# A change to a kernel

A Trainium2 kernel in raw Bass. Each change is traced through the code before it is run; then its result is given, and at the end why.

## The inputs

From the reference program:

~~~python
D_MODEL = 1024
BATCH = 1
SEQ = 512
DEPTH = 1
DEC_BATCH = 8
DEC_SEQ = 4
PAST_LEN = 256
PAGE_SIZE = 128
A_HEADS = 4
A_DQK = 128
A_DV = 256
A_CHUNK = 64
B_HEADS = 16
B_KV = 4
B_REP = B_HEADS // B_KV
B_HD = 64
CMP_BLOCK = 64
SEL_BLOCK = 64
N_SEL = 16
WINDOW = 512
SEL_QBLOCK = 64
WIN_QBLOCK = 128
P_HEADS = 8
P_NKEYS = 128
P_EXPERTS = P_NKEYS * P_NKEYS
P_DKEY = 256
P_DHALF = P_DKEY // 2
P_TOPK = 16
P_TBLOCK = 256
DN_ALPHA = (2.0 * DEPTH) ** 0.25
DN_BETA = (8.0 * DEPTH) ** -0.25
LN_EPS = 1e-5
NEG = -1e30
SPLIT_SIZES = (A_HEADS * A_DQK, A_HEADS * A_DQK, A_HEADS * A_DV, A_HEADS, A_HEADS, A_HEADS * A_DV,
               B_HEADS * B_HD, 2 * B_KV * B_HD, 2 * B_KV * B_HD, 2 * B_KV * B_HD, 3 * B_HEADS)
D_IN = sum(SPLIT_SIZES)
kernel_name = "hybrid_mlstm_nsa_peer_step"
~~~

The reference program's inputs, by name, type and shape:

~~~text
x_prompt: float32 [1, 512, 1024]
x_sample: float32 [8, 4, 1024]
cache_cmp_kv: float32 [20, 128, 2, 4, 64]
cache_slc_kv: float32 [20, 128, 2, 4, 64]
cache_win_kv: float32 [8, 256, 2, 4, 64]
state_C: float32 [8, 4, 128, 256]
state_n: float32 [8, 4, 128]
state_m: float32 [8, 4]
page_table: int32 [8, 2]
w_in: float32 [1024, 5688]
b_in: float32 [5688]
norm_a_g: float32 [1024]
nsa_pe: float32 [2, 64, 64]
nsa_w_cmp: float32 [2, 64, 64, 64]
w_br_a: float32 [1024, 1024]
w_br_b: float32 [1024, 1024]
w_merge: float32 [1024, 2048]
w_out: float32 [1024, 1024]
ln1_g: float32 [1024]
ln1_b: float32 [1024]
peer_wq: float32 [1024, 2048]
peer_keys: float32 [8, 2, 128, 128]
peer_u: float32 [16384, 1024]
peer_v: float32 [16384, 1024]
ln2_g: float32 [1024]
ln2_b: float32 [1024]
~~~

## The kernel

This version passes the check below. Parts that the changes do not touch are left out, as marked.

~~~python
# ... lines 1 to 3 stand in the diff
from concourse import mybir
ALU = mybir.AluOpType
ACT = mybir.ActivationFunctionType
AX = mybir.AxisListType
F32 = mybir.dt.float32
F32R = mybir.dt.float32r
I32 = mybir.dt.int32
U32 = mybir.dt.uint32
P = 128
D = 1024
DC = D // P
TP = 512
DB, DS = 8, 4
TS = DB * DS
T = TP + TS
ND = 3
TD = ND * 128
TG = T - TD
NT = 5
ROWS = [P] * 4 + [TS]
# ... lines 24 to 27 left out
AH, DQK, DV = 4, 128, 256
BH, KV, REP, HD = 16, 4, 4, 64
CB = 64
PH, PK, TOPK = 8, 128, 16
DN_ALPHA = 2.0 ** 0.25
# ... lines 33 to 41 left out
    def add(self, k=1):
# ... lines 43 to 46 left out
class Semaphores:
    def __init__(self, nc):
        self.nc, self.made = nc, []
    def __call__(self, name):
        self.made.append(self.nc.alloc_semaphore(name))
# ... lines 52 to 96 left out
def stage_project(nc, s, io):
# ... lines 98 to 110 left out
    for name, i in TILES:
        group_at.append(ng)
        unit_at.append(nu)
        tile_at.append(nt)
# ... lines 115 to 120 left out
    for k, (name, i) in enumerate(TILES):
# ... lines 122 to 124 left out
    group_tile = [k for k, (name, i) in enumerate(TILES) for _ in range(NGR if name in ROW_BLOCKS else 1)]
    row_no = {("v", 0): 0, ("v", 1): 1, ("sv", 0): 2}
    cmp0, ig_tile, k_last = TILES.index(("cmp", 0)), TILES.index(("ig", 0)), TILES.index(("k", 3))
    sem = Semaphores(nc)
    with ExitStack() as ctx:
# ... lines 130 to 143 left out
        def wait_used(eng, g):
# ... lines 145 to 148 left out
            elif q == NGR - 1:
# ... lines 150 to 169 left out
        def _(pe):
# ... lines 171 to 177 left out
            def tile(k):
# ... lines 179 to 183 left out
                for dc in range(DC):
                    if k == 0:
                        pe.wait_ge(xl_done, dc + 1)
                    for half in range(2):
                        t0, nt = TSPLIT[half]
                        out, toks = gm[0:n, (u + half) % 6, 0:nt], slice(t0, t0 + nt)
                        hi, lo = w_hi[:, g % 2, dc * P:dc * P + n], w_lo[:, g % 3, dc * P:dc * P + n]
                        pe.matmul(out, hi, s.xTh[:, dc, toks], start=(dc == 0), stop=False)
                        pe.matmul(out, hi, s.xTl[:, dc, toks], start=False, stop=False)
                        last = pe.matmul(out, lo, s.xTh[:, dc, toks], start=False, stop=(dc == DC - 1))
                        if dc == DC - 1:
                            last.then_inc(proj_psum, 1)
            def rows_block(k):
                for q in range(NGR):
                    g = group_at[k] + q
                    pe.wait_ge(wl_done, g + 1)
                    for t in range(NT):
                        rows, u = ROWS[t], unit_at[k] + t
                        if q == 0:
                            free(u)
                        for c in range(GC):
                            toks = slice(t * P, t * P + rows)
                            out, dc = gm[0:rows, u % 6, :], GC * q + c
                            hi, lo = w_hi[:, g % 2, c * 512:(c + 1) * 512], w_lo[:, g % 3, c * 512:(c + 1) * 512]
                            pe.matmul(out, s.xTh[:, dc, toks], hi, start=(dc == 0), stop=False)
                            pe.matmul(out, s.xTh[:, dc, toks], lo, start=False, stop=False)
                            last = pe.matmul(out, s.xTl[:, dc, toks], hi, start=False, stop=(dc == DC - 1))
                        if q == NGR - 1:
                            last.then_inc(proj_psum, 1)
                        elif t == NT - 1:
# ... lines 214 to 221 left out
            def turn_keys(t):
# ... lines 223 to 225 left out
                elif t == 1:
# ... lines 227 to 232 left out
            for k, (name, i) in enumerate(TILES):
# ... lines 234 to 242 left out
        def _(dve):
            dve.memset(s.vn[:, :, :, DV:DV + 1], 1.0).then_inc(ones_set, 1)
            def low(g):
                dve.wait_ge(wh_done, g + 1)
                dve.tensor_tensor(w_lo[:, g % 3, :], w_raw[:, g % 3, :], w_hi[:, g % 2, :].bitcast(F32),
                                  ALU.subtract).then_inc(wl_done, 1)
# ... lines 249 to 254 left out
            scale = {"q": 1.0, "k": DQK ** -0.5, "bq": -HD ** -0.5}
            kdup = 0
            for k, (name, i) in enumerate(TILES):
# ... lines 258 to 261 left out
                if name == "v" or name == "sv":
                    b = row_no[name, i]
                    for t in range(NT):
                        rows = ROWS[t]
# ... lines 266 to 277 left out
                for half in range(2):
# ... lines 279 to 285 left out
                    dve.wait_ge(proj_psum, u + half + 1)
# ... lines 287 to 296 left out
                    else:
                        dst = {"q": s.qT, "k": s.kT, "bq": s.bq_new}[name]
                        dve.tensor_scalar(dst[:, i, toks], src, bcol, scale[name], ALU.add, ALU.mult).then_inc(dve_done, 1)
# ... lines 300 to 314 left out
        def _(act):
# ... lines 316 to 332 left out
            for k, (name, i) in enumerate(TILES):
# ... lines 334 to 339 left out
                if name in ACT_TILES:
# ... lines 341 to 346 left out
                    for half in range(2):
                        t0, nt = TSPLIT[half]
                        act.wait_ge(proj_psum, u + half + 1)
# ... lines 350 to 418 left out
def stage_mlstm(nc, s, io):
# ... lines 420 to 473 left out
    sem = Semaphores(nc)
    with ExitStack() as ctx:
# ... lines 476 to 493 left out
        g_sent = [sem("g_sent0"), sem("g_sent1")]
        ps = ctx.enter_context(nc.psum_tensor("ps_m", [P, 8, 512], F32))
# ... lines 496 to 500 left out
        def _(sp):
# ... lines 502 to 513 left out
            for n in range(GT):
                sp.wait_ge(g_evac, 2 * n + 2)
                sp.dma_start(io.gate_pre[n], gst[:, n % 2, :]).then_inc(g_sent[n % 2], 16)
# ... lines 517 to 524 left out
        def _(pool):
            def low(n):
                pool.wait_ge(gwh_done, n + 1)
                pool.tensor_tensor(gw_lo[:, n % 3, :, :], gw_raw[:, n % 3, :, :], gw_hi[:, n % 2, :, :].bitcast(F32),
                                   ALU.subtract).then_inc(gwl_done, 1)
            def prepare(h):
# ... lines 531 to 538 left out
                pool.tensor_tensor(kwb[:, :, :], kws[:, :].unsqueeze(1).broadcast_to([TS, DB, DQK]),
                                   s.member[:, :].unsqueeze(2).broadcast_to([TS, DB, DQK]), ALU.mult).then_inc(prep_ready, 1)
# ... lines 541 to 578 left out
            for i in range(2):
                pool.wait_ge(c_sent[i], 32)
                pool.wait_ge(g_sent[i], 16 * DC)
        @block.tensor
        def _(pe):
            def fill(key):
                for step in range(*fill_at[key]):
                    u, dc = step // 8, step % 8
                    n, half = u // 2, u % 2
# ... lines 588 to 677 left out
            for n in range(2 * NT):
                i, rows = n // 2, ROWS[n // 2]
# ... lines 680 to 693 left out
        def _(dve):
# ... lines 695 to 714 left out
            dve.tensor_tensor(abr[:, :], m0[:, :], ms[:, :, DS - 1], ALU.subtract).then_inc(m_ready, 1)
# ... lines 716 to 719 left out
            dve.tensor_tensor(wsl[:, :], an[0:TS, 4, :], ps[0:TS, 4, 20:24], ALU.subtract).then_inc(an_ready, 1)
            dve.tensor_copy(n0T[:, :, :].rearrange("p b h -> p (b h)"), ps[:, 5, TS:2 * TS]).then_inc(an_ready, 1)
            dve.wait_ge(an_ready, 2)
            for h in range(AH):
# ... lines 724 to 726 left out
                for i in range(4):
                    dve.tensor_scalar(ew[:, offs[i]:offs[i] + widths[i]], ps[:, 0, i * P:TP], an[:, i, h:h + 1], 0.0,
                                      ALU.subtract, ALU.max).then_inc(dist_ready, 1)
# ... lines 730 to 734 left out
                dve.tensor_tensor(kw[:, :, :], s.kn[:, 0:4, h * DQK:(h + 1) * DQK],
                                  wt[:, :, h:h + 1].broadcast_to([P, 4, DQK]), ALU.mult).then_inc(kw_ready, 1)
# ... lines 737 to 794 left out
            def first_head(j):
                r = ROWS[j]
                dve.tensor_scalar(normalised(j, 0), s.vn[0:r, j, 0, 0:DV], mv[0:r, 0, j, 0:1], rstd[0:r, 0, j:j + 1],
                                  ALU.subtract, ALU.mult).then_inc(norm_dve, 1)
# ... lines 799 to 803 left out
            for i in range(2):
                dve.wait_ge(g_sent[i], 16 * DC)
            for n in range(2 * NT):
                i, rows = n // 2, ROWS[n // 2]
# ... lines 808 to 814 left out
        def _(act):
# ... lines 816 to 818 left out
            def gates(key):
                for u in range(fill_at[key][0] // 8, fill_at[key][1] // 8):
                    n, half = u // 2, u % 2
                    t0, nt = TSPLIT[half]
                    act.wait_ge(g_psum, u + 1)
                    if half == 0 and n >= 2:
                        act.wait_ge(g_sent[n % 2], 16 * (n // 2))
# ... lines 826 to 829 left out
            act.activation(lfrow[:, :], lfrow[:, :], ACT.Exp, scale=-1.0).then_inc(f_log, 1)
# ... lines 831 to 843 left out
            for h in range(AH):
                for i in range(5):
                    act.wait_ge(dist_ready, 5 * h + i + 1)
                    x = ew[:, offs[i]:offs[i] + widths[i]] if i < 4 else ews[:, :]
                    act.activation(x, x, ACT.Exp, scale=-1.0).then_inc(weight_ready, 1)
# ... lines 849 to 863 left out
            for j in range(NT):
                r = ROWS[j]
                for h in range(1, AH):
                    last = act.activation(normalised(j, h), s.vn[0:r, j, h, 0:DV], ACT.Identity, bias=nbias[0:r, h, j:j + 1],
                                          scale=rstd[0:r, h, j:j + 1])
# ... lines 869 to 893 left out
    sem = Semaphores(nc)
# ... lines 895 to 899 left out
        ps = ctx.enter_context(nc.psum_tensor("ps_c", [P, 8, 512], F32))
# ... lines 901 to 981 left out
def stage_attend_prompt(nc, s, io):
# ... lines 983 to 1002 left out
    sem = Semaphores(nc)
    with ExitStack() as ctx:
# ... lines 1005 to 1011 left out
        ps = ctx.enter_context(nc.psum_tensor("ps_a", [P, 8, 512], F32))
# ... lines 1013 to 1092 left out
        def _(dve):
# ... lines 1094 to 1139 left out
            def scale(u):
# ... lines 1141 to 1158 left out
        def _(act):
            act.activation(s.gden[:, 0:4, :], s.gat[:, 0:4, :], ACT.Exp, scale=-1.0)
            act.activation(s.gden[0:TS, 4, :], s.gat[0:TS, 4, :], ACT.Exp, scale=-1.0).then_inc(gate_exp, 1)
# ... lines 1162 to 1192 left out
def stage_attend_samples(nc, s, io):
# ... lines 1194 to 1196 left out
    rows = at("kv_rows", a0 + 512, [P, 2, 2, 4, 2 * KV * HD])
# ... lines 1198 to 1213 left out
    sel = at("sel", f0, [TS, 4, BH, 8])
# ... lines 1215 to 1219 left out
    sem = Semaphores(nc)
    with ExitStack() as ctx:
# ... lines 1222 to 1227 left out
        ps = ctx.enter_context(nc.psum_tensor("ps_s", [P, 8 * 512], F32))
        block = ctx.enter_context(nc.Block())
        @block.sync
        def _(sp):
            sp.dma_start(table[:, :], io.page_table.rearrange("b n -> (b n)").unsqueeze(0)).then_inc(table_in, 16)
            sp.wait_ge(table_in, 16)
            for j in range(4):
                if j >= 2:
                    sp.wait_ge(o_psum, j - 1)
                for c in range(4):
# ... lines 1238 to 1240 left out
                    sp.dma_start(rows[:, j % 2, 0, c, :], src).then_inc(rows_in[j % 2], 16)
                src = io.cache_win_kv[2 * j:2 * j + 2].rearrange("b (c p) a g d -> p (b c) (a g d)", p=P)
                sp.dma_start(rows[:, j % 2, 1, :, :], src).then_inc(rows_in[j % 2], 16)
        @block.gpsimd
        def _(pool):
# ... lines 1246 to 1252 left out
            pool.memset(sel[:, :, :, :], 1.0).then_inc(sel_ready, 1)
# ... lines 1254 to 1322 left out
        def keys_out(eng, copy, j, parity, done):
            for m in range(8 * j + parity, 8 * (j + 1), 2):
# ... lines 1325 to 1329 left out
                copy(dst, ps[0:HD, (m % 2) * 512:(m % 2 + 1) * 512].rearrange("d (g t) -> d g t", g=KV)).then_inc(done, 1)
        @block.vector
        def _(dve):
# ... lines 1333 to 1373 left out
            for j in range(4):
# ... lines 1375 to 1377 left out
                dve.tensor_tensor_reduce(out=pcs[:, :], in0=ps[:, 7 * 512 + 384:7 * 512 + 392], in1=cbias[:, :],
                                         scale=1.0, scalar=-3e38, op0=ALU.add, op1=ALU.max, accum_out=mx[:, 0:1])
# ... lines 1380 to 1417 left out
def stage_merge(nc, s, io):
# ... lines 1419 to 1428 left out
    sem = Semaphores(nc)
    with ExitStack() as ctx:
        w_in, g_in = [[sem(f"m_w{i}_{m}") for m in range(2)] for i in range(2)], [sem("m_g0"), sem("m_g1")]
        wh_done, wl_done, yh_done, yl_done = sem("m_wh"), sem("m_wl"), sem("m_yh"), sem("m_yl")
        m_psum, g_done, p_done, m_done = sem("m_psum"), sem("m_gates"), sem("m_prods"), sem("m_done")
        ps = ctx.enter_context(nc.psum_tensor("ps_g", [P, 8, 512], F32))
# ... lines 1435 to 1448 left out
        def _(pe):
            for u in range(2 * DC):
                q, half = u // 2, u % 2
# ... lines 1452 to 1467 left out
        def _(act):
# ... lines 1469 to 1480 left out
            for q in range(DC):
# ... lines 1482 to 1485 left out
                act.activation(sg[:, q % 2, :, :], sg[:, q % 2, :, :], ACT.Sigmoid).then_inc(g_done, 1)
        @block.vector
        def _(dve):
            def low(q, m):
                dve.wait_ge(wh_done, 2 * q + m + 1)
                dve.tensor_tensor(w_lo[:, q % 2, m, :, :], w_raw[:, q % 2, m, :, :], w_hi[:, q % 2, m, :, :].bitcast(F32),
                                  ALU.subtract).then_inc(wl_done, 1)
# ... lines 1493 to 1501 left out
            for u in range(2 * DC):
                ec, half = u // 2, u % 2
                toks = slice(half * HALF, (half + 1) * HALF)
                if half == 0 and ec + 1 < DC:
                    for m in range(2):
                        low(ec + 1, m)
                dve.wait_ge(g_done, ec + 1)
# ... lines 1509 to 1519 left out
def norm_rows(dve, link, x, st, mv, rs, eps_done, sqrt_done, n, g, b, rows):
    link(dve.bn_stats(st[0:rows, 0, :], x[:, 0:512]))
    link(dve.bn_stats(st[0:rows, 1, :], x[:, 512:D]))
    link(dve.bn_aggr(mv[0:rows, :], st[0:rows, :, :].rearrange("p a b -> p (a b)")))
    dve.tensor_scalar(rs[0:rows, 0:1], mv[0:rows, 1:2], LN_EPS, None, ALU.add).then_inc(eps_done, 1)
    dve.wait_ge(sqrt_done, n + 1)
    link(dve.reciprocal(rs[0:rows, 1:2], rs[0:rows, 0:1]))
    link(dve.tensor_scalar(x, x, mv[0:rows, 0:1], rs[0:rows, 1:2], ALU.subtract, ALU.mult))
    link(dve.tensor_tensor(x, x, g[0:rows, :], ALU.mult))
    return dve.tensor_tensor(x, x, b[0:rows, :], ALU.add)
QW = 256
NQ = PH * 2
def stage_norm1(nc, s, io):
# ... lines 1533 to 1544 left out
    sem = Semaphores(nc)
    with ExitStack() as ctx:
# ... lines 1547 to 1550 left out
        ps = ctx.enter_context(nc.psum_tensor("ps_n", [P, 8, 512], F32))
# ... lines 1552 to 1605 left out
        def _(dve):
# ... lines 1607 to 1610 left out
            def low(t):
                for q in range(2):
                    n = 2 * t + q
                    dve.wait_ge(t_hi, n + 1)
                    src = ps[:, 4 + n % 4, :].rearrange("p (c t) -> p c t", c=4)[:, :, 0:ROWS[t]]
                    cs, ts = slice(4 * q, 4 * q + 4), slice(t * P, t * P + ROWS[t])
                    dve.tensor_tensor(s.hTl[:, cs, ts], src, s.hTh[:, cs, ts].bitcast(F32), ALU.subtract).then_inc(t_lo, 1)
            dve.wait_ge(gb_in, 32)
            for t in range(NT):
# ... lines 1620 to 1625 left out
                for q in range(2):
                    last = dve.scalar_tensor_tensor(out=hr[0:r, t % 2, q * 512:(q + 1) * 512],
                                                    in0=xr[0:r, t % 2, q * 512:(q + 1) * 512], scalar=DN_ALPHA,
# ... lines 1629 to 1633 left out
                if 1 <= t <= ND:
                    low(t - 1)
# ... lines 1636 to 1666 left out
TB = 64
GJ = 4
NG = PK // GJ
def stage_peer(nc, s, io):
# ... lines 1671 to 1695 left out
    UB = 4
    u_raw = at("u_raw", 41424, [P, UB, DC, P])
    u_lo = at("u_lo", 41424, [P, UB, DC, P], F32R)
    u_hi = at("u_hi", 45520, [P, UB, DC, P], F32R)
    gas = at("gelu_out", 9648, [P, 2, 2, TD])
    QD = TB // 4
    NQD = TD // 4
    NTB = TD // TB
# ... lines 1704 to 1707 left out
    GR = len(row_at)
    grow = [at(f"gathered{i}", row_at[i], [P, D]) for i in range(GR)]
# ... lines 1710 to 1713 left out
    sel = at("pick_row", 13232, [P, 64], F32R)
    wz = at("sample_w", 32560, [P, 4, 8 * 32])
    hid = at("sparse_hid", 33584, [P, TG])
    gls = at("sparse_gelu", 33744, [P, TG])
    idx = at("sparse_idx", 33904, [P, TG], U32)
# ... lines 1719 to 1733 left out
    wt = at("e_w", 38704, [P, 2, TD])
    hr = at("h2", 944, [P, 4, D])
    st = at("ln2_st", 34192, [P, 2, 6])
# ... lines 1737 to 1754 stand in the diff
    sem = Semaphores(nc)
    with ExitStack() as ctx:
        w_in, keys_in = s.wq_in, s.keys_in
        q_psum, q_done, sc_psum, sc_done, sc_free = (sem("q_psum"), sem("q_done"), sem("ksc_psum"), sem("ksc_done"),
                                                     sem("ksc_free"))
        chain, iotas = sem("q_chain"), sem("iotas")
        e_in, e_done, res_ready, r_psum, r_done = (sem("sel_ein"), sem("sel_edone"), sem("sel_res"), sem("sel_psum"),
# ... lines 1762 to 1768 stand in the diff
        idx_ready = sem("idx_ready")
        row_in = [sem(f"row_in{i}") for i in range(GR)]
        hb_in, hb_split, hb_ready, hb_psum = sem("hb_in"), sem("hb_split"), sem("hb_ready"), sem("hb_psum")
        hid_done, gls_done, wz_zero, wz_ready, sp_psum, sp_read = (sem("hid_done"), sem("gls_done"), sem("wz_zero"),
                                                                   sem("wz_ready"), sem("sp_psum"), sem("sp_read"))
# ... lines 1774 to 1779 left out
        w_mul, wh_done, vh_done, vl_done, w_done = sem("w_mul"), sem("wh_done"), sem("vh_done"), sem("vl_done"), sem("w_done")
        o_psum, y_psum, hr_in = sem("eo_psum"), sem("ey_psum"), sem("hr_in")
        eps_done, sqrt_done, y_ready, y_sent = sem("y_eps"), sem("y_sqrt"), sem("y_ready"), sem("y_sent")
# ... lines 1783 to 1790 stand in the diff
            def load_u(n):
                sp.dma_start(u_raw[:, n % UB, :, :].rearrange("p c a -> p (c a)"),
                             io.peer_uT[n].rearrange("p c a -> p (c a)")).then_inc(u_in[n % UB], 16)
# ... lines 1794 to 1798 left out
            for n in range(UB):
# ... lines 1800 to 1806 left out
            for n in range(NCH):
                if n + UB < NCH:
                    sp.wait_ge(h_psum, n + 1)
                    load_u(n + UB)
                if n % 2:
                    sp.wait_ge(gelu_done, n + 1)
# ... lines 1813 to 1815 left out
                if n == R_AT:
                    sp.wait_ge(topk_done, 1)
                    load_rows(2)
                for q in quads(n):
                    if q % QD == QD - 1:
                        b = q // QD
                        sp.wait_ge(g_done, q + 1)
                        sp.dma_start(io.gates[:, :, b * TB * GJ:(b + 1) * TB * GJ].rearrange("g p x -> p g x"),
                                     gbuf[b % 2][:, :, :, :].rearrange("p g t j -> p g (t j)")).then_inc(g_sent[b % 2], 16)
                if n == SG_AT:
# ... lines 1826 to 1829 left out
                if n == SL_AT:
                    sp.wait_ge(g_sent[0], 16 * (NTB // 2))
                    sp.wait_ge(g_sent[1], 16 * (NTB // 2))
                    sp.wait_ge(hid_done, TG)
                    sp.wait_ge(sp_psum, TS // 4)
# ... lines 1835 to 1838 left out
            sp.wait_ge(h_psum, NCH)
            for c in range(2):
                sp.wait_ge(ga_sent[c], 16 * (NCH // 4))
# ... lines 1842 to 1854 left out
            for n, t in enumerate(last_tiles):
# ... lines 1856 to 1859 left out
        def _(pool):
# ... lines 1861 to 1864 left out
            def load_v(g):
                pool.dma_start(v_raw[g % 2][:, :, :], v_v[:, g * GJ:(g + 1) * GJ, :]).then_inc(v_in[g % 2], 16)
            def gather(table, row, column, landed):
                pool.indirect_dma_start(out=row, out_offset=None, in_=table,
                                        in_offset=bass.IndirectOffsetOnAxis(ap=idx[:, column:column + 1], axis=0))\
                    .then_inc(landed, 16)
            def sparse_rows(sg):
                if sg >= 2:
                    pool.wait_ge(sv_psum, sg - 1)
# ... lines 1874 to 1902 stand in the diff
            for c in range(2):
                pool.wait_ge(ga_sent[c], 16 * (NCH // 4))
            pool.wait_ge(g_psum, NQD)
            sparse_rows(0)
            sparse_rows(1)
            for g in range(2, NG):
                pool.wait_ge(o_psum, GJ * (g - 1))
                load_v(g)
                sparse_rows(g)
        @block.tensor
        def _(pe):
# ... lines 1914 to 1920 left out
                        last = pe.matmul(ps[0:ROWS[t], 4 + n % 4, c * P:(c + 1) * P], qt[:, c, t * P:t * P + ROWS[t]],
                                         keysT[:, 4 * grp + c, :], start=True, stop=True)
                    last.then_inc(sc_psum, 1)
# ... lines 1924 to 1934 stand in the diff
                pe.wait_ge(uh_done, n + 1)
                if n < 2:
                    pe.wait_ge(q_done, 2 * NQ)
# ... lines 1938 to 1948 stand in the diff
            def turn_chosen():
                pe.wait_ge(sc_done, 4 * NT)
                for t in range(NT):
# ... lines 1952 to 1959 left out
            def gate_table(q):
                pe.wait_ge(oh_ready, q + 1)
                if q >= 2:
                    pe.wait_ge(g_done, q - 1)
                for c in range(4):
                    last = pe.matmul(ps[:, 2 + q % 2, c * P:(c + 1) * P], one_a[:, q % 2, c, :], one_b[:, q % 2, c, :],
                                     start=True, stop=True)
                last.then_inc(g_psum, 1)
# ... lines 1968 to 1979 stand in the diff
                pe.wait_ge(wzb_ready, sg + 1)
                for g in range(4):
                    pe.wait_ge(srow_in[4 * (sg % 2) + g], 16 * (sg // 2 + 1))
                for half in range(2):
                    for g in range(4):
                        last = pe.matmul(ps[32 * g:32 * g + 32, 6 + half, :], wzb[:, sg % 2, g, 31 - sg:63 - sg],
                                         srow[4 * (sg % 2) + g][:, half * 512:(half + 1) * 512], start=(sg == 0),
                                         stop=(sg == 31))
                last.then_inc(sv_psum, 1)
            def out_tile(g, c, t):
                u, ts = g % 2, slice(t * P, (t + 1) * P)
                for w, v in ((whi, v_hi), (whi, v_lo), (wlo, v_hi)):
                    for half in range(2):
                        last = pe.matmul(ps[:, 2 * t + half, :], w[u][:, c, ts], v[u][:, c, half * 512:(half + 1) * 512],
# ... lines 1994 to 1997 left out
            for x in range(NQ):
                if x % 2 == 0:
                    pe.wait_ge(w_in[(x // 2) % 3], 16 * (x // 6 + 1))
                for half in range(2):
                    u = 2 * x + half
                    if u >= 4:
                        pe.wait_ge(q_done, u - 3)
                    for dc in range(DC):
                        last = pe.matmul(ps[:, u % 4, 0:HALF], ring[:, (x // 2) % 3, dc, (x % 2) * P:(x % 2 + 1) * P],
                                         hT[:, dc, half * HALF:(half + 1) * HALF], start=(dc == 0), stop=(dc == DC - 1))
                    last.then_inc(q_psum, 1)
# ... lines 2009 to 2016 stand in the diff
                for q in quads(n):
                    gate_table(q)
                for second, i in rows[early:]:
                    if not second:
                        row_spread(i)
                    elif i % 4 == 3:
                        sample_out(i // 4)
            pe.wait_ge(g_done, NQD)
            pe.wait_ge(hid_done, TG)
            for g in range(NG):
                if g < NG - 1:
# ... lines 2028 to 2035 stand in the diff
                            last = out_tile(g, c, t)
                        last.then_inc(o_psum, 1)
                        if c == 2:
# ... lines 2039 to 2048 left out
        def _(act):
            def high(n):
                act.wait_ge(u_in[n % UB], 16 * (n // UB + 1))
                act.copy(u_hi[:, n % UB, :, :], u_raw[:, n % UB, :, :]).then_inc(uh_done, 1)
            def gelu(n):
                act.wait_ge(h_psum, n + 1)
                if n >= 4 and n % 2 == 0:
                    act.wait_ge(ga_sent[n // 2 % 2], 16 * (n // 4))
                act.activation(gas[:, n // 2 % 2, n % 2, :], ps[:, n % 2, 0:TD], ACT.Gelu).then_inc(gelu_done, 1)
            def scaled(q):
                act.wait_ge(oh_raw, q + 1)
                for c in range(4):
                    t = 4 * q + c
                    last = act.activation(one_b[:, q % 2, c, :], one_b[:, q % 2, c, :], ACT.Identity, scale=chosen[:, 0, t:t + 1])
                last.then_inc(oh_ready, 1)
            def gate_copy(q):
                b = q // QD
                act.wait_ge(g_psum, q + 1)
                if q % QD == 0 and b >= 2:
                    act.wait_ge(g_sent[b % 2], 16 * (b // 2))
                dst = gbuf[b % 2][:, :, 4 * (q % QD):4 * (q % QD) + 4, :].rearrange("p g t j -> p t g j")
                act.copy(dst, ps[:, 2 + q % 2, :].rearrange("p (t g j) -> p t g j", t=4, j=GJ)).then_inc(g_done, 1)
# ... lines 2071 to 2093 left out
            for n in range(NCH):
                if n + 2 < NCH:
                    high(n + 2)
                for q in quads(n):
                    scaled(q)
                gelu(n)
                if n == E_AT:
# ... lines 2101 to 2104 left out
                if n == R_AT:
# ... lines 2106 to 2111 left out
                for q in quads(n):
                    gate_copy(q)
                if n == HB_AT:
# ... lines 2115 to 2118 left out
                if n == SG_AT:
                    act.wait_ge(hid_done, TS)
                    act.activation(gls[:, P:TG], hid[:, P:TG], ACT.Gelu).then_inc(gls_done, 1)
                if n == W_AT - 1:
                    act.wait_ge(hid_done, TG)
                    act.activation(gls[:, 0:P], hid[:, 0:P], ACT.Gelu).then_inc(gls_done, 1)
                if W_AT <= n < W_AT + GJ:
                    v_high(0, n - W_AT)
                if W_AT + 2 <= n < W_AT + 2 + GJ:
                    if n == W_AT + 2:
                        act.wait_ge(g_psum, NQD)
                    w_high(0, n - W_AT - 2)
            act.wait_ge(eps_done, 1)
            act.activation(rs[:, 0:1], rs[:, 0:1], ACT.Sqrt).then_inc(sqrt_done, 1)
            for g in range(1, NG):
                if g == 1:
                    act.wait_ge(h_psum, NCH)
# ... lines 2136 to 2144 left out
        def _(dve):
# ... lines 2146 to 2149 left out
            def choose(h0, t, r):
                v = top1[0:r, t, 2 * h0:2 * (h0 + HC), :].rearrange("p (h c) k -> p h c k", c=2)
                first, second = v[:, :, 0, :], v[:, :, 1, :]
                dve.tensor_tensor(cand[0:r, :, 0:16], first[:, :, 0:1].broadcast_to([r, HC, 16]), second, ALU.add)
                dve.tensor_tensor(cand[0:r, :, 16:72].rearrange("p h (a b) -> p h a b", b=8),
                                  first[:, :, 1:8].unsqueeze(3).broadcast_to([r, HC, 7, 8]),
                                  second[:, :, 0:8].unsqueeze(2).broadcast_to([r, HC, 7, 8]), ALU.add)
                dve.tensor_copy(idxf[0:r, :, :, :].rearrange("p c h k -> p h c k"),
                                idx1[0:r, t, 2 * h0:2 * (h0 + HC), :].rearrange("p (h c) k -> p h c k", c=2))
                link(dve.tensor_tensor(cand[0:r, :, 72:80], first[:, :, 8:16],
                                       second[:, :, 0:1].broadcast_to([r, HC, 8]), ALU.add))
# ... lines 2161 to 2174 left out
                link(dve.tensor_tensor(oh[0:r, :, :, :], partf[0:r, :, :].unsqueeze(3).broadcast_to(full),
                                       i16[0:r, :].unsqueeze(1).unsqueeze(1).broadcast_to(full), ALU.is_equal))
                for c in range(2):
                    o = oh[0:r, c, :, :].rearrange("p (h k) n -> p h k n", h=HC)
                    num = idxf[0:r, c, :, :].unsqueeze(2).broadcast_to([r, HC, TOPK, TOPK])
# ... lines 2180 to 2183 left out
            def one_hots(q):
                if q >= 2:
                    dve.wait_ge(g_psum, q - 1)
                full = [P, 4, PK]
                for i, one in ((1, one_a), (2, one_b)):
                    last = dve.tensor_tensor(one[:, q % 2, :, :], i128[:, :].unsqueeze(1).broadcast_to(full),
                                             chosen[:, i, 4 * q:4 * q + 4].unsqueeze(2).broadcast_to(full), ALU.is_equal)
                last.then_inc(oh_raw, 1)
            def sparse_dot(i):
                k, s = row_of[0, i], token(i)
# ... lines 2194 to 2200 stand in the diff
                if c == 0:
                    dve.wait_ge(gt_in[g % 2], 16 * (g // 2 + 1))
                    dve.wait_ge(gin_in[g % 2], 16 * (g // 2 + 1))
# ... lines 2204 to 2207 left out
            def lows(g, c):
                n = GJ * g + c
                dve.wait_ge(vh_done, n + 1)
                dve.tensor_tensor(v_lo[g % 2][:, c, :], v_raw[g % 2][:, c, :], v_hi[g % 2][:, c, :].bitcast(F32),
                                  ALU.subtract).then_inc(vl_done, 1)
# ... lines 2213 to 2218 stand in the diff
                dve.tensor_copy(wzb[:, sg % 2, :, 31], wsp[:, sg:P:32]).then_inc(wzb_ready, 1)
            def norm_stats(y):
                link(dve.bn_stats(st[:, 0, :], y[:, 0:512]))
# ... lines 2222 to 2224 left out
            def norm_last(y, n):
                dve.wait_ge(sqrt_done, n)
                link(dve.reciprocal(rs[:, 1:2], rs[:, 0:1]))
                link(dve.tensor_scalar(y, y, mv[:, 0:1], rs[:, 1:2], ALU.subtract, ALU.mult))
# ... lines 2229 to 2231 left out
            for n in range(NT * NQ // 4):
# ... lines 2233 to 2241 left out
                if grp == 3:
                    dve.tensor_tensor(res[0:r, t, 0, :, :], top2[0:r, t, :, :],
                                      top2[0:r, t, :, 0:1].broadcast_to([r, PH, TOPK]), ALU.subtract).then_inc(e_in, 1)
            for t in range(NT):
# ... lines 2246 to 2251 left out
                dve.tensor_tensor(res[0:r, t, 0, :, :], res[0:r, t, 0, :, :],
                                  sums[0:r, :].unsqueeze(2).broadcast_to([r, PH, TOPK]), ALU.mult).then_inc(res_ready, 1)
            dve.memset(wz[:, :, :], 0.0).then_inc(wz_zero, 1)
# ... lines 2255 to 2257 left out
            dve.sem_inc(topk_done, 1)
            dve.wait_ge(r_done, NT)
            dve.memset(hs[:, :], 0.0).then_inc(hs_zero, 1)
            dve.scalar_tensor_tensor(out=idx[:, :], in0=chosen[:, 1, TD:T], scalar=float(PK), in1=chosen[:, 2, TD:T],
                                     op0=ALU.mult, op1=ALU.add).then_inc(idx_ready, 1)
            dve.tensor_tensor(sel[:, :], s.ident[:, 0:64], s.ident[:, 64:P], ALU.add)
            for i in range(3):
                dve.wait_ge(hb_split, i + 1)
# ... lines 2266 to 2276 stand in the diff
                                      chosen[:, 0, TP:T].rearrange("p (q g) -> p g q", g=4), ALU.mult).then_inc(wz_ready, 1)
            dve.wait_ge(sp_psum, TS // 4)
            dve.wait_ge(hid_done, TG)
# ... lines 2280 to 2286 stand in the diff
            dve.wait_ge(gls_done, 2)
            dve.tensor_tensor(wsp[:, :], gls[:, 0:P], chosen[:, 0, TD:TP], ALU.mult).then_inc(wsp_ready, 1)
            norm_stats(ys)
# ... lines 2290 to 2305 left out
            for n, t in enumerate(last_tiles):
# ... lines 2307 to 2312 left out
                for q in range(2):
                    last = dve.scalar_tensor_tensor(out=hr[:, t, q * 512:(q + 1) * 512],
                                                    in0=hr[:, t, q * 512:(q + 1) * 512], scalar=DN_ALPHA,
# ... lines 2316 to 2328 left out
def program(nc, tensors):
    io = Names()
    io.x_prompt = tensors["x_prompt"]
    io.x_sample = tensors["x_sample"]
    io.cache_slc_kv = tensors["cache_slc_kv"]
    io.cache_win_kv = tensors["cache_win_kv"]
    io.state_C = tensors["state_C"]
    io.state_n = tensors["state_n"]
    io.state_m = tensors["state_m"]
    io.page_table = tensors["page_table"]
    io.branch_tiles = tensors["branch_tiles"]
    io.merge_tiles = tensors["merge_tiles"]
    io.w_out = tensors["w_out"]
    io.ln1_g = tensors["ln1_g"]
    io.ln1_b = tensors["ln1_b"]
    io.peer_wq = tensors["peer_wq"]
    io.peer_keysT = tensors["peer_keys"]
    io.peer_u = tensors["peer_u"]
    io.peer_uT = tensors["peer_uT"]
    io.peer_v = tensors["peer_v"]
    io.ln2_g = tensors["ln2_g"]
    io.ln2_b = tensors["ln2_b"]
    io.y_prompt = tensors["y_prompt"]
    io.y_sample = tensors["y_sample"]
    io.p_C = tensors["p_C"]
    io.p_n = tensors["p_n"]
    io.p_m = tensors["p_m"]
    io.s_C = tensors["s_C"]
    io.s_n = tensors["s_n"]
    io.s_m = tensors["s_m"]
    io.x_T = tensors["x_T"]
    io.w_tiles = tensors["w_tiles"]
    io.b_cols = tensors["b_cols"]
    io.b_rows = tensors["b_rows"]
    io.g_cols = tensors["g_cols"]
    io.pe_cols = tensors["pe_cols"]
    io.w_cmp = tensors["w_cmp"]
    io.cache_cmp_T = tensors["cache_cmp_T"]
    io.cache_win_kT = tensors["cache_win_kT"]
    io.cmp_T = tensors["cmp_T"]
    io.slc_kT = tensors["slc_kT"]
    io.slc_v = tensors["slc_v"]
    io.win_kT = tensors["win_kT"]
    io.win_v = tensors["win_v"]
    io.s_win_kT = tensors["s_win_kT"]
    io.s_win_v = tensors["s_win_v"]
    s = place(nc)
    io.bq_rows = nc.dram_tensor("bq_rows", (P, BH // 2, T), F32, kind="Internal").ap()
    io.gate_pre = nc.dram_tensor("gate_pre", (2 * DC, P, T), F32, kind="Internal").ap()
    io.h_rows = nc.dram_tensor("h_rows", (T, D), F32, kind="Internal").ap()
    io.gates = nc.dram_tensor("gate_tables", (NG, P, TD * GJ), F32, kind="Internal").ap()
    io.gelus = nc.dram_tensor("hidden_gelu", (NG, P, GJ * TD), F32, kind="Internal").ap()
# ... lines 2381 to 2387 left out
def lay_projection(laid):
    w, b = laid.pop("w_in"), laid.pop("b_in")
    gate_cols = np.r_[2048:2056, 5640:5688]
    tiles, cols, rows = [], [], []
    for name, i in TILES:
        if name in ROW_BLOCKS:
            c = np.arange(1024 + 512 * i, 1536 + 512 * i) if name == "v" else np.r_[4872:5128, 5384:5640]
            rows.append(b[c])
            tiles += list(w[:, c].reshape(NGR, GC, P, 512).transpose(0, 2, 1, 3).reshape(NGR, P, GC * 512))
# ... lines 2397 to 2401 left out
        tiles.append(block.reshape(DC, P, P).transpose(1, 0, 2).reshape(P, DC * P))
        cols.append(bias)
    laid["w_tiles"] = np.stack(tiles)
    laid["b_rows"] = np.stack(rows)
    laid["b_cols"] = np.stack(cols + [np.zeros(P, np.float32)] * (40 - len(cols)), axis=1)
def kernel(**inputs):
    import concourse.bacc as bacc
    from concourse.bass_utils import run_bass_kernel_spmd
# ... lines 2410 to 2424 left out
    laid["peer_uT"] = laid["peer_u"].reshape(PK, PK, DC, P).transpose(1, 3, 2, 0)
# ... lines 2426 to 2439 left out
    rows = [a[0:TP].reshape(1, TP, 2, KV, HD) for a in (cmp, slc, win)]
    new = [a[TP:T].reshape(DB, DS, 2, KV, HD) for a in (cmp, slc)]
    return (out["y_prompt"], out["y_sample"], rows[0], rows[1], rows[2], out["p_C"], out["p_n"], out["p_m"],
            new[0], new[1], s_win, out["s_C"], out["s_n"], out["s_m"])
~~~

## The check

Each version is built for the chip and then run in the instruction-level simulator with its race detector on. The run must end, and the outputs must be finite and agree with the reference within bounds. A version can fail by a data race, a semaphore race, a deadlock, NaN or inf, wrong values, a read of memory that it has not written, or a refusal by the build. The simulator fills memory that was never written with NaN and refuses most reads of bytes that still belong to an earlier tile.

## Change 1, to the kernel above

~~~diff
--- before.py
+++ after.py
@@ -1,3 +1,4 @@
+import itertools
 from contextlib import ExitStack
 import numpy as np
 import concourse.bass as bass
@@ -1737,18 +1738,15 @@
     mv = at("ln2_mv", 34208, [P, 2])
     rs = at("ln2_rs", 34216, [P, 2])
     NCH = PK
-    E_AT, R_AT, HB_AT, G_AT, GPC = 40, 42, 44, 46, 2
-    S_AT, S_LEN, SG_AT, SL_AT = 48, 68, 68, 118
+    E_AT, R_AT, HB_AT, G_AT, G_LEN = 40, 42, 44, 46, 58
+    S_AT, S_LEN, V_AT, V_LEN, SG_AT, SL_AT = 49, 68, 106, 12, 68, 118
     W_AT = 121
-    fetch = []
-    for i in range(TG):
-        fetch.append((0, i))
-        if i >= 60 and i % 12 == 0 and i < 156:
-            fetch += [(1, i // 12 * 4 - 20 + g) for g in range(4)]
+    due = [(S_AT + i * S_LEN / TG, 0, i) for i in range(TG)] + [(V_AT + i // 4 * V_LEN / 8, 1, i) for i in range(TS)]
+    due.sort()
+    fetch = [item[1:] for item in due]
     row_of = {item: k for k, item in enumerate(fetch)}
-    def fetched(n):
-        lo, hi = (min(max((m - S_AT) * len(fetch) // S_LEN, 0), len(fetch)) for m in (n, n + 1))
-        return fetch[lo:hi]
+    def rows_due(n):
+        return [item[1:] for item in due if n <= item[0] < n + 1]
     def token(i):
         return P + i if i < TS else i - TS
     v_v = io.peer_v.rearrange("(a b) d -> a b d", a=PK)
@@ -1762,7 +1760,7 @@
                                                    sem("sel_done"))
         topk_done = sem("topk_done")
         u_in = [sem(f"u_in{i}") for i in range(UB)]
-        uh_done, ul_done, h_psum, gelu_done = sem("u_high_done"), sem("u_low_done"), sem("eh_psum"), sem("gelu_done")
+        uh_done, ul_done, ul_late, h_psum, gelu_done = sem("u_high_done"), sem("u_low_done"), sem("u_low_late"), sem("eh_psum"), sem("gelu_done")
         ga_sent = [sem("ga_sent0"), sem("ga_sent1")]
         oh_raw, oh_ready, g_psum, g_done = sem("onehots_raw"), sem("onehots"), sem("gt_psum"), sem("gt_done")
         g_sent = [sem("gt_sent0"), sem("gt_sent1")]
@@ -1783,8 +1781,8 @@
         ps = ctx.enter_context(nc.psum_tensor("ps_e", [P, 8, 512], F32))
         block = ctx.enter_context(nc.Block())
         def quads(n):
-            q0 = GPC * (n - G_AT)
-            return range(q0, q0 + GPC) if 0 <= q0 < NQD else range(0)
+            lo, hi = (min(max((m - G_AT) * NQD // G_LEN, 0), NQD) for m in (n, n + 1))
+            return range(lo, hi)
         last_tiles = (3, 0, 1, 2)
         @block.sync
         def _(sp):
@@ -1874,29 +1872,23 @@
                 for g in range(4):
                     r = 4 * (sg % 2) + g
                     gather(io.peer_v, srow[r][:, :], 32 * g + sg, srow_in[r])
-            for n in range(NCH):
+            for n in range(G_AT + 1):
                 pool.wait_ge(uh_done, n + 1)
                 pool.tensor_tensor(u_lo[:, n % UB, :, :], u_raw[:, n % UB, :, :], u_hi[:, n % UB, :, :].bitcast(F32),
                                    ALU.subtract).then_inc(ul_done, 1)
-                if n == S_AT:
-                    pool.wait_ge(idx_ready, 1)
-                    pool.wait_ge(hb_ready, 3)
-                for second, i in fetched(n):
-                    k = row_of[second, i]
-                    if k >= GR:
-                        used_by_pe, x = fetch[k - GR]
-                        if used_by_pe:
-                            pool.wait_ge(sp_psum, x // 4 + 1)
-                        else:
-                            pool.wait_ge(hid_done, x + 1)
-                    gather(io.peer_v if second else io.peer_u, grow[k % GR][:, :], token(i), row_in[k % GR])
-                if n == SL_AT - 6:
-                    pool.wait_ge(topk_done, 1)
-                    pool.wait_ge(g_sent[1], 16 * (NTB // 2))
-                    load_v(0)
-                if n == SL_AT:
-                    pool.wait_ge(g_sent[0], 16 * (NTB // 2))
-                    load_v(1)
+            pool.wait_ge(idx_ready, 1)
+            pool.wait_ge(hb_ready, 3)
+            for k, (second, i) in enumerate(fetch):
+                if k >= GR:
+                    used_by_pe, x = fetch[k - GR]
+                    if used_by_pe:
+                        pool.wait_ge(sp_psum, x // 4 + 1)
+                    else:
+                        pool.wait_ge(hid_done, x + 1)
+                gather(io.peer_v if second else io.peer_u, grow[k % GR][:, :], token(i), row_in[k % GR])
+            for g in range(2):
+                pool.wait_ge(g_sent[1 - g], 16 * (NTB // 2))
+                load_v(g)
             pool.wait_ge(h_psum, NCH)
             pool.wait_ge(hid_done, TG)
             pool.wait_ge(sp_psum, TS // 4)
@@ -1924,11 +1916,11 @@
             def row_spread(i):
                 pe.wait_ge(hb_ready, 3)
                 pe.wait_ge(r_done, NT)
-                if i:
-                    pe.wait_ge(hid_done, i)
+                if i >= 2:
+                    pe.wait_ge(hid_done, i - 1)
                 pair, j = (2, i) if i < TS else ((i - TS) // 64, (i - TS) % 64)
                 for half in range(2):
-                    last = pe.matmul(ps[:, 6 + half, :], sel[:, j:j + 1].broadcast_to([P, P]),
+                    last = pe.matmul(ps[:, 6 - 2 * (i % 2) + half, :], sel[:, j:j + 1].broadcast_to([P, P]),
                                      hb[pair][:, half * 512:(half + 1) * 512], start=True, stop=True)
                 last.then_inc(hb_psum, 1)
             def hidden(n, spread):
@@ -1938,11 +1930,16 @@
                 else:
                     pe.wait_ge(gelu_done, n - 1)
                 for dc in range(DC):
+                    if dc % 4 == 0 and dc // 4 < len(spread):
+                        row_spread(spread[dc // 4])
                     pe.matmul(ps[:, n % 2, 0:TD], u_hi[:, n % UB, dc, :], hTh[:, dc, :], start=(dc == 0), stop=False)
                     pe.matmul(ps[:, n % 2, 0:TD], u_hi[:, n % UB, dc, :], hTl[:, dc, :], start=False, stop=False)
-                for i in spread:
+                for i in spread[2:]:
                     row_spread(i)
-                pe.wait_ge(ul_done, n + 1)
+                if n <= G_AT:
+                    pe.wait_ge(ul_done, n + 1)
+                else:
+                    pe.wait_ge(ul_late, n - G_AT)
                 for dc in range(DC):
                     last = pe.matmul(ps[:, n % 2, 0:TD], u_lo[:, n % UB, dc, :], hTh[:, dc, :], start=False, stop=(dc == DC - 1))
                 last.then_inc(h_psum, 1)
@@ -1968,12 +1965,14 @@
             def sample_out(q):
                 if q == 0:
                     pe.wait_ge(wz_ready, 1)
+                if q == 0:
+                    pe.wait_ge(g_done, NQD)
                 rows = [row_of[1, 4 * q + g] for g in range(4)]
                 for k in rows:
                     pe.wait_ge(row_in[k % GR], 16 * (k // GR + 1))
                 for half in range(2):
                     for g in range(4):
-                        last = pe.matmul(ps[32 * g:32 * g + 32, 4 + half, :], wz[:, g, 32 * q:32 * q + 32],
+                        last = pe.matmul(ps[32 * g:32 * g + 32, 2 + half, :], wz[:, g, 32 * q:32 * q + 32],
                                          grow[rows[g] % GR][:, half * 512:(half + 1) * 512], start=(q == 0), stop=(q == 7))
                 last.then_inc(sp_psum, 1)
             def sparse_out(sg):
@@ -2009,8 +2008,8 @@
                 if x % 4 == 3:
                     score(x // 4)
             for n in range(NCH):
-                rows = fetched(n - 1)
-                early = 1 if rows and not rows[0][0] else 0
+                rows = rows_due(n)
+                early = len(list(itertools.takewhile(lambda item: not item[0], rows)))
                 hidden(n, [i for second, i in rows[:early]])
                 if n == R_AT:
                     turn_chosen()
@@ -2028,8 +2027,8 @@
                     for c in range(GJ):
                         pe.wait_ge(w_done, GJ * g + c + 1)
                         pe.wait_ge(vl_done, GJ * g + c + 1)
-                        for t in (1, 2, 0):
-                            if g == 0 and c == 0 and t == 2:
+                        for t in (2, 0, 1):
+                            if g == 0 and c == 0 and t == 1:
                                 pe.wait_ge(sp_read, 1)
                             if g == 0 and c == 0 and t == 0:
                                 pe.wait_ge(gelu_done, NCH)
@@ -2194,7 +2193,7 @@
                 dve.wait_ge(row_in[k % GR], 16 * (k // GR + 1))
                 dve.wait_ge(hb_psum, i + 1)
                 row = grow[k % GR][:, :].rearrange("p (a b) -> p a b", a=2)
-                dve.tensor_tensor_reduce(out=row, in0=row, in1=ps[:, 6:8, :], scale=1.0, scalar=0.0, op0=ALU.mult,
+                dve.tensor_tensor_reduce(out=row, in0=row, in1=ps[:, 6 - 2 * (i % 2):8 - 2 * (i % 2), :], scale=1.0, scalar=0.0, op0=ALU.mult,
                                          op1=ALU.add, accum_out=hid[:, s:s + 1]).then_inc(hid_done, 1)
             def weigh(g, c):
                 n = GJ * g + c
@@ -2213,6 +2212,10 @@
                 dve.wait_ge(wh_done, n + 1)
                 dve.tensor_tensor(wlo[g % 2][:, c, :], wt[:, c % 2, :], whi[g % 2][:, c, :].bitcast(F32),
                                   ALU.subtract).then_inc(w_done, 1)
+            def low(n):
+                dve.wait_ge(uh_done, n + 1)
+                dve.tensor_tensor(u_lo[:, n % UB, :, :], u_raw[:, n % UB, :, :], u_hi[:, n % UB, :, :].bitcast(F32),
+                                  ALU.subtract).then_inc(ul_late, 1)
             def sparse_weights(sg):
                 if sg >= 2:
                     dve.wait_ge(sv_psum, sg - 1)
@@ -2266,11 +2269,18 @@
                 dve.tensor_tensor(hb[i][64:P, :], hb_raw[i][64:P, :], hb_hi[i][64:P, :].bitcast(F32),
                                   ALU.subtract).then_inc(hb_ready, 1)
             for n in range(G_AT, NCH):
-                for q in quads(n):
+                spread = [i for second, i in rows_due(n) if not second]
+                ahead = quads(n)
+                if ahead:
+                    one_hots(ahead[0])
+                if spread:
+                    sparse_dot(spread[0])
+                if n + 1 < NCH:
+                    low(n + 1)
+                for q in ahead[1:]:
                     one_hots(q)
-                for second, i in fetched(n - 1):
-                    if not second:
-                        sparse_dot(i)
+                for i in spread[1:]:
+                    sparse_dot(i)
                 if n == SG_AT:
                     dve.wait_ge(gls_done, 1)
                     dve.tensor_tensor(wz[:, :, 0:232:33], gls[:, P:TG].rearrange("p (q g) -> p g q", g=4),
@@ -2280,7 +2290,7 @@
             dve.wait_ge(hs_in, 64)
             for q in range(2):
                 last = dve.scalar_tensor_tensor(out=ys[:, q * 512:(q + 1) * 512], in0=hs[:, q * 512:(q + 1) * 512],
-                                                scalar=DN_ALPHA, in1=ps[:, 4 + q, :], op0=ALU.mult, op1=ALU.add)
+                                                scalar=DN_ALPHA, in1=ps[:, 2 + q, :], op0=ALU.mult, op1=ALU.add)
             last.then_inc(sp_read, 1)
             dve.wait_ge(sp_read, 1)
             dve.memset(wzb[:, :, :, :], 0.0).then_inc(wz_zero, 1)
~~~

### Trace

1. The hunks, in order.
 - Import of `itertools`.
 - Schedule constants: `GPC` gives way to `G_LEN=58`. `S_AT` goes 48→49, `V_AT, V_LEN = 106, 12` are new, and `due`/`rows_due` replace `fetched`.
 - New semaphore `ul_late`.
 - `quads` is spread over 58 steps.
 - Pool: lows only for n in 0..46, then gathers, then `load_v`.
 - PE: `row_spread` uses banks 6,7 (even i) or 4,5 (odd i) and waits `hid_done >= i-1`. Spreads move between hi matmuls. `ul_late` waits are added.
 - `sample_out` moves to banks 2,3 after `g_done >= NQD`.
 - PE main loop uses `rows_due(n)`, and `out_tile` order becomes 2,0,1.
 - DVE: `sparse_dot` banks, `low(n)`, the new loop, and `ys` read from banks 2,3.

2. Constants. TD=384, TG=160, TS=32, NQD=96, TB=64, QD=16, NTB=6, NCH=128. `quads(46)`: lo=0, hi=96//58=1, so [0]. `quads(47)`: 1..192//58=3, so [1,2]. `quads(103)`: 57*96//58=94 to 96, so [94,95]. All 96 are issued by n=103. At most two fall in a step, and never zero in 46..103.

3. The `due` list. First-table row i is at 49+0.425i; i=159 gives 116.575. Second rows: i//4=0..7 at 106+1.5*(i//4), so 106, 107.5, 109, ... 116.5. Sorting uses (time, kind, i). `rows_due(49)`: i=0,1,2 (49, 49.425, 49.85). `rows_due(116)`: from 116.15 (i=158), 116.5 (second, 28..31), 116.575 (i=159). `fetch` holds 192 entries, and `row_of` keys are (0,i) and (1,i), as used.

4. Does bank 4,5 now collide with an older user? Scores write `ps[..., 4 + n % 4, ...]` and are finished before `r_done`, if `turn_chosen` follows them. `row_spread` waits `r_done >= NT` and `hb_ready >= 3`. The left-out `turn_chosen` lines write unknown banks, but the DVE idx computation follows `r_done`. The HB split of hidden rows uses `hb_raw` loads. In the old code banks 4,5 held the `sample_out` accumulation from the second rows onward, so they were free between r_done and that point. Banks 4,5 are next written by `out_tile` with t=2, and banks 6,7 by `sparse_out`.

5. Double-buffering of the spread. `row_spread(i)` waits `hid_done >= i-1`, so dots 0..i-2 are done. Dot i-2 is the last reader of banks 6-2*(i%2). Dot i waits `hb_psum >= i+1`. Even i gives 6:8 and odd gives 4:6 on both sides. i<2 has no wait: i=1 writes 4,5 after `r_done`, and score readers are complete because `chosen` comes after all of them. This closes.

6. Deadlock between PE and DVE around `low`. In DVE step n the order is one_hots(ahead[0]), sparse_dot(spread[0]), low(n+1), remaining one_hots, remaining dots. DVE low(n+1) waits `uh_done >= n+2`. ACT high(n+1) is issued in ACT step n-1, before gelu(n-1), and high(n+2) in step n. ACT step n-1 comes before scaled(quads(n-1)). ACT high(m) waits `u_in`; load_u(m) waits `h_psum >= m-UB+1`, that is m-3. For m=n+1 that is h_psum ≥ n-2, so hidden(n-3) is done. This is early enough.
 `u_hi` slot reuse by high(n+2) overwrites the slot of n-2. It waits `u_in`, which waits `h_psum`. Raw and lo share address 41424, so load_u(n+4) overwrites u_lo n only after h_psum n+1, which follows PE use and therefore the DVE low too.

7. PE step n: hidden(n) waits uh_done n+1 and gelu_done n-1, then spreads. spread[0] sits before dc 0, spread[1] before dc 4, and the third after. Then comes the wait on `ul_late >= n-46`. low(47) is the first `ul_late` increment and comes in DVE step 46, so hidden(47) waits ≥1, which matches. hidden(127) waits 81; lows 47..127 are 81 in number.
 In hidden(49), spreads 0,1,2 are all issued before the ul wait. Spread 2 waits hid_done ≥1 (dot 0). DVE low(49) came in step 48. DVE dot 0 in step 49 waits `row_in` and hb_psum 1. This closes.
 Middle step n: does PE spread i (i-1 dots needed) wait on a dot that is behind something needing PE step n? The last spread i needs dot i-2. If three spreads a,a+1,a+2 exist, a+2 needs dot a, which is spread[0] of DVE step n. It sits behind one_hots(ahead[0]), which waits `g_psum >= q-1`, that is gate q-2. Gate q-2 belongs to PE step n-1 or earlier since q is first of step n. This closes. Spread a+1 needs a-1, from step n-1 on DVE.

8. `early` against the DVE. The takewhile covers first-table items ahead of a second one; the rest run after the gate tables. For n=106: items 106.0 second (i=0..3) and first rows at 49+0.425i in [106,107): i=135 gives 106.375, i=136 gives 106.8. Sorted, the seconds come first, so early=0 and `rows[0:]` runs sample_out(0), row_spread(135), row_spread(136) after hidden(106). DVE step 106: sparse_dot(135) waits hb_psum 136, which PE issues after hidden(106). hidden(106) needs ul_late 60, which is low(106), DVE step 105. Satisfied. sample_out(0) waits wz_ready (DVE step 68), g_done 96 (ACT step 103) and `row_in`.
 n=107: first i=137 (107.225), second 4..7 at 107.5, then i=138 (107.65). DVE: dot 137, low(108), dot 138. This closes.

9. Pool gathers in one run. Entry k≥GR waits on the consumer of k-GR. Pool is past its lows after n=46, and low(46) needs uh_done 47. `idx_ready` and `hb_ready` come from DVE before its loop at G_AT. hb_ready needs `hb_split`, perhaps from ACT at HB_AT=44, which is independent of Pool beyond lows. Could gather order block a consumer? Consumption on PE/DVE follows `fetch`, except that DVE may run firsts ahead of seconds. Gather (0,135) waits only for k-GR, whose consumer is earlier in the order. sample_out(0) needs its four rows gathered, and their predecessors are firsts before 135, already runnable. GR is ≥4, as the old code grouped four too. Each group of four seconds is contiguous, so a gather within a group cannot wait on its own group while GR≥4.

10. Slot write safety: `hid_done >= x+1` counts dots in order, and `sp_psum >= x//4+1` likewise. row_in per slot rises by 16 in order, with one outstanding DMA per slot. The idx columns are ready.

11. Semaphore order on `g_sent` in Pool: v load 0 waits g_sent[1] and load 1 waits g_sent[0], each ≥ 48, as before. The old `topk_done` wait before load_v(0) is gone. topk guards buffers written by the top-k stage; `idx_ready` is incremented on DVE after `sem_inc(topk_done, 1)`. The DVE is a FIFO, but more strongly, idx depends on `r_done` and thus on `res_ready` from the DVE. `cand`-type scratch writes precede these through link chains.
 load_v(0) previously waited at n=112; it now also follows row 191's issue, which needs dots near i=150. Does its region overlap the gather rows or `hb`? The old load at n=112 also ran beside active gathers, and load_v(1) at 118 came after all of them were issued. The old load ran while hid work up to 159 was active, so those regions are disjoint. Its old ordering also included u_lo Pool work only, same-slot independent.

12. Banks 2,3 for `sample_out`: the gate tables write them and ACT reads, with g_done 96 as the guard. It then accumulates q=0..7 with start only at q=0. Four groups g write partitions 32g..32g+31, which are separate quadrants, so each start clears only its own. No other PE write touches banks 2,3 until `out_tile` t=1 (banks 2,3), guarded by `sp_read >= 1` at t==1. The first t=2 writes 4,5: last readers are dots, and PE waits hid_done ≥ TG. t=0 writes 0,1 after `gelu_done`. The epilogue readers use hidden waits per `last_tiles`, and c/t completion of the last group falls in elided lines. The old order 1,2,0 became 2,0,1 with `last` on t=1; `last.then_inc(o_psum)` covers all three since matmuls finish in order. The `if c == 2` line and what follows are unchanged.

13. Does any ACT reader collide with banks 4,5 in steps 49 onward? HB work on ACT at 44 uses `hb_psum`-less loads and elided lines. DVE dot and PE use of a pair are ordered by semaphore, while the other pair is in different banks.

14. SBUF written by low on DVE: `u_lo` overwrites `u_raw` in place, after ACT has read it (`uh_done`). The raw landing is seen through ACT's wait on u_in, transitively. SP's load_u overwriting u_lo waits h_psum, which follows `ul_late`. Pool's lows of u_lo stop at n=46; DVE low(47) uses slot 3, last used by n=43, then reloaded by DMA. This closes. The name `low` is new in this DVE block; the printed peer block shows `lows` but no other `low`. `s` in `sparse_dot` is local.

15. SP at SL_AT=118 waits hid_done 160 and sp_psum 8, and load_u(n+4) for n>118 comes after. Last rows: dot 159 and sample_out(7) are at step 116, reached by PE before 118. SP step 118 has already issued load_u(122) before that wait. SP gates step: b at q%16==15 waits g_done q+1 inside SP step n; PE and ACT step n reach it with u loads up to n+4 issued. ACT `act.wait_ge(hid_done, TS)` at SG_AT=68: dots to 31 need 49+13.2=62. At W_AT-1=120 all 160 are done. wz at DVE step 68 sits after low(69) and waits gls_done 1 from ACT step 68, which comes after gelu(68); hidden(68) needs low(68). This closes.

16. ACT scaled(q) in step n precedes gelu(n) and waits oh_raw. The second one_hots of step n sits behind dot spread[0], which needs PE's spread in hidden(n), and low(n+1), which needs high(n+1) from ACT step n-1. hidden(n) needs gelu_done n-1, which is gelu(n-2), ACT step n-2. No cycle. one_hots second (q+1) waits g_psum ≥ q, gate q-1, from step n-1. At n=47, q=2 waits g_psum ≥1, gate 0 of PE step 46. Fine.

17. Weighing. The riskiest new access is the `sample_out` accumulation in banks 2,3, closed by `pe.wait_ge(g_done, NQD)` and by `sp_read` before t=1. Next is the spread in banks 4,5, closed by `hid_done >= i-1`. The residue is elided lines such as the address overlaps and `turn_chosen` banks. No printed line yields a fault, so a pass is forecast.

Verdict before the run: it passes the check (chance of passing: 75 in 100).

### Result

The version deadlocked.

~~~text
DeadlockException: Deadlock detected!
simulate(): machine quiescent with 9 timeline(s) still parked — deadlock:
  Core 0: DVE waits for ACT, ACT waits for DVE.
  Core 0: DVE is stuck at I-24727 (TensorTensor, kernel.py:2217): u_high_done (Sem121) is 126 and must be >= 127. ACT I-22085 (TensorCopy, kernel.py:2051) would add 1, but comes 1 instruction after I-22083, where ACT is stuck; 1 more instruction would add to it.
  Core 0: ACT is stuck at I-22083 (TensorCopy, kernel.py:2075): w_mul (Sem171) is 0 and must be >= 1. DVE I-24748 (TensorTensor, kernel.py:2206) would add 1, but comes 12 instructions after I-24727, where DVE is stuck; 127 more instructions would add to it.
  Core 0: PE is stuck at I-17645 (EventSemaphore, just before kernel.py:1935): u_high_done (Sem121) is 126 and must be >= 127. ACT I-22085 (TensorCopy, kernel.py:2051) would add 1, but comes 1 instruction after I-22083, where ACT is stuck; 1 more instruction would add to it.
  Core 0: SP is stuck at I-10891 (DMACopy, kernel.py:1812): gelu_done (Sem125) is 124 and must be >= 126. ACT I-22088 (Activation, kernel.py:2056) would add 1, but comes 3 instructions after I-22083, where ACT is stuck; 3 more instructions would add to it.
  Core 0: PL is stuck at I-11876 (EventSemaphore, just after kernel.py:1864): eh_psum (Sem124) is 126 and must be >= 128. P
~~~

## Trying a fix

ACT and DVE wait for each other. With `W_AT = 121`, ACT step 123 reaches `w_high(0, 0)`, which needs `w_mul` 1. `high(126)` belongs to ACT step 124, so `uh_done` stays at 126 (highs 0 to 125) and `gelu_done` at 124. DVE step 125 issues `low(126)`, which needs `uh_done` 127. The multiply that raises `w_mul` stands 12 instructions later, likely after the loop. The change's `low(n + 1)` set this off: previously the DVE loop needed no late highs. DVE leaves its loop only after `high(127)`, issued in ACT step 125. Four one-per-step `w_high` calls do not fit in steps 125 to 127. A repair must place all four after that high; the last step does so, still ahead of the `eps_done` wait. PE and SP follow the cycle; the PL line is cut.

~~~diff
--- before.py
+++ after.py
@@ -2124,8 +2124,8 @@
                 if W_AT <= n < W_AT + GJ:
                     v_high(0, n - W_AT)
-                if W_AT + 2 <= n < W_AT + 2 + GJ:
-                    if n == W_AT + 2:
-                        act.wait_ge(g_psum, NQD)
-                    w_high(0, n - W_AT - 2)
+                if n == NCH - 1:
+                    act.wait_ge(g_psum, NQD)
+                    for c in range(GJ):
+                        w_high(0, c)
             act.wait_ge(eps_done, 1)
             act.activation(rs[:, 0:1], rs[:, 0:1], ACT.Sqrt).then_inc(sqrt_done, 1)
~~~

By ACT step 127 every high and gelu has been issued, so DVE can finish `low(127)` and reach the multiplies before ACT waits on `w_mul`. Four calls keep the `wh_done` counts, and they stay before the square root. The `v_high` call for c of 2 loses no printed wait, though `v_high(0, 3)` now precedes the `g_psum` wait and the first `w_mul` wait. The residue is a fault in left-out lines, such as an address overlap or the changed output order, that the deadlock hid. Chance of passing: 80 in 100.

The patched version passed the check.

The pass confirms that the cycle is gone and shows no second fault; the patched version was not run on a chip. The patch cures the fault and keeps the change, giving up the interleaving of the first `w_high` calls with the last gelus on ACT. "A repair must place all four after that high" is too strong: Pool could take the last lows. "likely after the loop" needs no guess, since the printed DVE loop holds no `weigh`.

## Why change 1 failed

The deciding rule comes from the code and the message: each engine's stream is in order, and two streams wait on each other. Before the change the lows were on Pool. The DVE loop waited on no `uh_done`, so it could leave and reach `weigh`. The Trainium skill's page on debugging hangs names unsatisfiable semaphore waits as a hang cause, so a chip would hang too (not run).

The trace in hindsight. Step 6 went wrong. It placed `high(n+2)` in ACT step n, which is right, but then called it "early enough" after following only the `u_in` wait. Step 7's count, "lows 47..127 are 81 in number", is right, but a matching count does not show that the increments can arrive. Neither checked what stands ahead of `high` on ACT in the last trips. Step 15 followed ACT's side work only to W_AT-1 = 120, and step 16 covered `scaled` and `gelu`. Step 16's "No cycle" is therefore false at DVE step 125: it took `high(n+1)` from ACT step n-1 as given. Step 17's "No printed line yields a fault" rests on the same gap. No step visited `w_high(0, n - W_AT - 2)` at n = 123.

The printed code shows it. The DVE loop is printed in full and contains no `weigh` call. The body of `w_high` and the end of `weigh` are left out, but the message fills the gap. It puts the add to `w_mul` at line 2206, the last line of `weigh`, and ACT's wait for it at a copy that comes after `high(125)` and `gelu(123)` and before `high(126)`, which is where `w_high(0, 0)` stands.

Step 11's claim that the early `load_v` regions are disjoint from the others, and step 9's GR≥4, were inferences from the old schedule, not readings of the addresses. The pass of the patched version showed no fault at either.

To carry over. When work that waits on another engine moves into an engine's loop, run the last trips of both loops. Check every item that stands ahead of the awaited work in the other engine's stream: none may wait for something that this engine produces only after the moved work, be it later in the loop or after it.
